# A change to a kernel

A Trainium2 kernel in raw Bass. Each change is traced through the code before it is run; then its result is given, and at the end why.

## The inputs

From the reference program:

~~~python
D_MODEL = 1024
BATCH = 1
SEQ = 1024
DEPTH = 1
DEC_BATCH = 8
DEC_SEQ = 4
PAST_LEN = 1024
PAGE_SIZE = 128
PLE_DIM = 256
GROUP_W = D_MODEL // 4
CONV_W = 3
POOL_WINDOWS = (2, 4, 8, 16)
POOL_GW = GROUP_W // len(POOL_WINDOWS)
POOL_BUF = max(POOL_WINDOWS) - 1
DSA_HEADS = 4
DSA_HD = GROUP_W // DSA_HEADS
IDX_HEADS = 8
IDX_HD = 64
IDX_SCALE = IDX_HEADS ** -0.5 * IDX_HD ** -0.5
TOPK_MAX = 256
DIFF_HEADS = 4
DIFF_VD = GROUP_W // DIFF_HEADS
DIFF_QD = DIFF_VD // 2
D_FF = 2816
Q_BLOCK = 128
EPS = 1e-6
SPLIT_SIZES = (GROUP_W, GROUP_W, GROUP_W,
               GROUP_W,
               DSA_HEADS * DSA_HD, DSA_HD, DSA_HD,
               IDX_HEADS * IDX_HD, IDX_HEADS, IDX_HD,
               DIFF_HEADS * 2 * DIFF_QD, DIFF_HEADS * 2 * DIFF_QD, DIFF_HEADS * DIFF_VD)
D_IN = sum(SPLIT_SIZES)
kernel_name = 'hymba_style_hybrid_decode_step'
~~~

The reference program's inputs, by name, type and shape:

~~~text
x_prompt: float32 [1, 1024, 1024]
x_sample: float32 [8, 4, 1024]
state_conv_a: float32 [1, 8, 2, 256]
state_pool: float32 [1, 8, 15, 256]
state_ffn: float32 [1, 8, 2, 2816]
cache_c_k: float32 [80, 1, 128, 64]
cache_c_v: float32 [80, 1, 128, 64]
cache_c_idx: float32 [80, 1, 128, 64]
cache_d_k: float32 [80, 1, 128, 4, 64]
cache_d_v: float32 [80, 1, 128, 4, 64]
page_table: int32 [8, 8]
p_prompt: float32 [1, 1, 1024, 256]
p_sample: float32 [1, 8, 4, 256]
norm_mix: float32 [1, 1024]
w_in: float32 [1, 1024, 2760]
conv_a: float32 [1, 3, 256]
pool_maps: float32 [1, 4, 64, 64]
pool_scale: float32 [1, 256]
diff_lambda: float32 [1, 4, 32]
diff_subln: float32 [1, 64]
w_out: float32 [1, 1024, 1024]
norm_ffn: float32 [1, 1024]
w_gate: float32 [1, 1024, 2816]
w_up: float32 [1, 1024, 2816]
conv_ffn: float32 [1, 3, 2816]
w_down: float32 [1, 2816, 1024]
norm_ple: float32 [1, 1024]
w_ple_gate: float32 [1, 1024, 1024]
w_ple: float32 [1, 256, 1024]
norm_final: float32 [1024]
~~~

## The kernel

This version passes the check below. Parts that the changes do not touch are left out, as marked.

~~~python
import math
from contextlib import ExitStack
import numpy as np
import concourse.bass as bass
from concourse import mybir
P = 128
D = 1024
KC = D // P
SEQ, DB, DT = 1024, 8, 4
NS = DB * DT
NT = SEQ + NS
TC = NT // 3
QT = SEQ // P
PAST, PAGE = 1024, 128
NPG = PAST // PAGE
NK = PAST + NS
# ... lines 17 to 19 left out
TOPK = 256
HD = 64
# ... lines 22 to 27 left out
BIG = 1e30
GB, GC, GH, PV = 0, 2, 4, 6
KA, KB, QI, CQ, DK, DQ, CV, DV = 8, 9, 10, 14, 16, 18, 20, 21
# ... lines 31 to 37 left out
TILES = list(range(TOPK // P, QT))
SC_AT = {i: sum((j + 1) * P for j in TILES if j < i) for i in TILES}
# ... lines 40 to 45 stand in the diff
def layout(pieces):
    at, out = 0, {}
    for name, n in pieces:
        out[name] = (at, n)
        at += n
# ... lines 51 to 62 stand in the diff
            return ctx.enter_context(nc.sbuf_tensor(name, shape, dt))
        def sem(name):
            return ctx.enter_context(nc.semaphore(name))
        arena_at = (nc.sbuf_base + 31) // 32 * 32
        arena = sb("arena", [P, 2 * KC * NT])
# ... lines 68 to 70 left out
        def carve(n):
            taken[0] += n
            assert taken[0] <= 2 * KC * NT
            return arena[:, taken[0] - n:taken[0]]
        vtok = carve((QT + 1) * 384).rearrange("p (t f) -> p t f", f=384)
        SC = carve(SC_N)
        YF = carve(SC_N)
        YY = YF.bitcast(u16)
        y_hi, y_lo = YY[:, 0:SC_N], YY[:, SC_N:2 * SC_N]
        kring = carve(2 * NPG * PAGE).rearrange("p (s g c) -> p s g c", s=2, c=PAGE)
# ... lines 81 to 87 stand in the diff
        cf = carve(4)
        rs4 = carve(20)
        lamw = carve(4)
        CP = carve(P)
# ... lines 92 to 99 left out
        pages = sb("pages", [P, 3 * 2 * KC * P])
# ... lines 101 to 107 left out
        TN = sb("TN", [P, 3, NT])
        small = sb("small", [P, 40])
        ps = [ctx.enter_context(nc.psum_tensor(f"ps{j}", [P, 4, 512], f32)) for j in range(2)]
        def c_(name, rows=P):
            at, n = CONST[name]
            return cst[0:rows, at:at + n]
# ... lines 114 to 116 left out
        class Chain:
            def __init__(self, eng, name):
                self.eng, self.sem, self.n = eng, sem(name), 0
            def link(self, ins):
# ... lines 121 to 126 stand in the diff
        ones_set = sem("ones_set")
        w_raw = [sem("w_raw0"), sem("w_raw1")]
# ... lines 129 to 135 left out
        def split_lo(dve, n, slot):
            dve.wait_ge(w_hi, n + 1)
            nc.vector.tensor_tensor(wl[:, slot], wr[:, slot], wh[:, slot].bitcast(f32), ALU.subtract).then_inc(w_lo, 1)
# ... lines 139 to 144 left out
        class Norm:
            def __init__(self, name, src, gain, split=True):
                self.src, self.gain, self.split = src, p_(gain), split
                self.sq, self.sum, self.stat = sem(name + "_squares"), sem(name + "_sums"), sem(name + "_stat")
# ... lines 149 to 151 left out
            def act(self, act, ready):
                for k in range(KC):
                    ready(act, k)
                    if k >= 3:
                        act.wait_ge(self.sum, k - 2)
                    dst = TN[:, 0] if k == 0 else TN[:, 1 + k % 2]
                    nc.scalar.activation(dst, self.src(k), ACT.Square).then_inc(self.sq, 1)
# ... lines 159 to 162 left out
                if self.split:
                    for k in range(KC):
                        act.wait_ge(self.xn, k + 1)
                        nc.scalar.activation(xh[:, k], TN[:, 1 + k % 2], ACT.Copy).then_inc(self.hi, 1)
            def dve(self, dve):
                for k in range(1, KC):
                    dve.wait_ge(self.sq, k + 1)
                    if k > 1:
                        dve.wait_ge(self.sum, k - 1)
                    nc.vector.tensor_tensor(TN[:, 0], TN[:, 0], TN[:, 1 + k % 2], ALU.add).then_inc(self.sum, 1)
# ... lines 173 to 178 left out
                for k in range(KC):
# ... lines 180 to 183 left out
                    if self.split:
                        dve.wait_ge(self.hi, k + 1)
                        nc.vector.tensor_tensor(xl[:, k], TN[:, 1 + k % 2], xh[:, k].bitcast(f32),
                                                ALU.subtract).then_inc(self.lo, 1)
# ... lines 188 to 195 left out
            def pe(self, pe):
                pe.wait_ge(self.sum, KC - 1)
# ... lines 198 to 221 left out
            last.then_inc(w_used, 1)
        relu = TN[:, 0:2]
# ... lines 224 to 233 stand in the diff
        idx_mm, idx_relu, idx_acc = sem("idx_product"), sem("idx_relu"), sem("idx_sum")
        d_mixed, maps_mm, maps_cp = sem("pool_input"), sem("pool_mapped"), sem("pool_copied")
        lam_sum, lam_exp = sem("lambda_sums"), sem("lambda_exps")
        IDX = [(i, h) for i in TILES for h in range(IDXH)]
        def causal(i):
            return CM[:, SEQ - (i + 1) * P:SEQ]
        def scores(j):
            if j < len(TILES):
                i = TILES[j]
                return SC_AT[i], (i + 1) * P, P
            return SC_S, NK, NS
# ... lines 245 to 255 stand in the diff
            return sum(maps_of(a) for a in range(n)) + m
        def tile_no(n):
            return sum(ITEMS[a][0] in PROMPT for a in range(n)) // 4
        def sample_no(n):
            return sum(ITEMS[a][0] not in PROMPT for a in range(n))
        def ends_tile(n):
            return ITEMS[n][0] in PROMPT and ITEMS[n][2] == 3
# ... lines 263 to 265 left out
        exp_done = sem("exponentials")
        combined = sem("maps_combined")
        p_tr = sem("probs_transposed")
        p_cp = sem("probs_copied")
# ... lines 270 to 273 left out
        yt_ready = sem("tile_output")
        o_tr = sem("tile_transposed")
        o_cp = sem("tile_stored")
        def flat(pair, rows=slice(0, P)):
# ... lines 278 to 287 left out
        def pe_idx(pe):
            for u, (i, h) in enumerate(IDX):
                if u >= 2:
                    pe.wait_ge(idx_relu, u - 1)
                half = slice(HD * (h % 2), HD * (h % 2) + HD)
                keys = KA if h % 2 else KB
                S = (i + 1) * P
# ... lines 295 to 308 left out
        def pe_logits(pe, n):
            kind, i, h = ITEMS[n]
            for m in range(maps_of(n)):
# ... lines 312 to 315 left out
                if kind in PROMPT:
                    S = (i + 1) * P
                    if kind == "diff":
                        r = HD * (h % 2) + 32 * m
                        part, q, k = slice(r, r + 32), DQ + h // 2, DK + h // 2
                    else:
                        part, q, k = slice(HD * (h % 2), HD * (h % 2) + HD), CQ + h // 2, KB if h % 2 else KA
# ... lines 323 to 347 left out
        def pe_outputs(pe, n):
            kind, i, h = ITEMS[n]
            pe.wait_ge(p_cp, n + 1)
            pt = PT[:, n % 2]
            if kind in PROMPT:
                if h == 0 and tile_no(n) >= 2:
                    pe.wait_ge(o_cp, tile_no(n) - 1)
                v = P + HD * h if kind == "diff" else 0
                for b in range(i + 1):
# ... lines 357 to 362 stand in the diff
                        if kind == "sdiff":
                            v = diff_pages(i, g // 4)[:, g % 4, 256 + c * P:256 + (c + 1) * P] if g < NPG else vtok[0:NS, QT, P + c * P:P + (c + 1) * P]
# ... lines 365 to 370 left out
        def pe_transposes(pe, n):
            kind, i, h = ITEMS[n]
# ... lines 373 to 386 left out
        def pe_item(pe, n):
# ... lines 388 to 393 left out
            if 0 <= n - 4 < NI and ends_tile(n - 4):
                tile = tile_no(n - 4)
                pe.wait_ge(yt_ready, tile + 1)
# ... lines 397 to 404 left out
        def act_idx(act):
            for u, (i, h) in enumerate(IDX):
                S = (i + 1) * P
                act.wait_ge(idx_mm, u + 1)
                if u >= 2:
                    act.wait_ge(idx_acc, u - 1)
                nc.scalar.activation(relu[:, u % 2, 0:S], flat(u % 2)[:, 0:S], ACT.Relu, scale=IDX_SCALE).then_inc(idx_relu, 1)
# ... lines 412 to 424 left out
        def act_item(act, n):
            if 0 <= n - 2 < NI and ITEMS[n - 2][0] not in PROMPT:
                kind, i, h = ITEMS[n - 2]
# ... lines 428 to 430 left out
                else:
                    o = bank(5)[0:HD, 0:32].rearrange("p (b h t) -> p h b t", b=2, h=4)
                    for h in range(4):
                        half = slice(HD * (h % 2), HD * (h % 2) + HD)
                        last = nc.scalar.activation(samples(Z[half, GH + h // 2])[:, 2 * i:2 * i + 2], o[:, h], ACT.Copy)
                last.then_inc(so_cp, 1)
            if n < NI:
                kind, i, h = ITEMS[n]
                act.wait_ge(neg_max, n + 1)
                prompt = kind in PROMPT
                rows, S = (P, (i + 1) * P) if prompt else (32, NK)
                for m in range(maps_of(n) if prompt else 1):
                    col = 2 * (n % 2) + m
                    p = Pb[0:rows, n % 2, m, 0:S]
                    last = nc.scalar.activation(p, p, ACT.Exp, bias=nm[0:rows, col:col + 1], scale=SCALE[kind], accum_out=sm[0:rows, col:col + 1])
                last.then_inc(exp_done, 1)
            if 0 <= n - 1 < NI:
                kind, i, h = ITEMS[n - 1]
# ... lines 449 to 455 left out
                        last = nc.scalar.activation(pt[:, b * P:b * P + w], bank(4 + b // 4)[:, 0:w], ACT.Copy)
                else:
# ... lines 458 to 463 stand in the diff
                act.wait_ge(o_tr, tile + 1)
                for j in range(2):
                    src = bank(6 + tile % 2)[:, 256 + j * P:256 + (j + 1) * P]
                    dst = Z[:, (PV if kind == "diff" else GH) + j, i * P:(i + 1) * P]
# ... lines 468 to 474 stand in the diff
                if u:
                    dve.wait_ge(idx_acc, u)
# ... lines 477 to 482 stand in the diff
            Us, Ts = (a[:, 2 + SEQ:n].rearrange("p (b t) -> p b t", t=6) for a in (U, T))
            st = p_("st_conv").rearrange("p (c b t) -> p c b t", c=2, t=2)[:, c]
            w = p_("conv_a")[:, 3 * c:3 * c + 3]
            tok = lambda slot: Z[:, slot, SEQ:NT].rearrange("p (b t) -> p b t", t=DT)
# ... lines 487 to 533 left out
        def dve_lambda(dve, link):
# ... lines 535 to 537 left out
            nc.vector.tensor_tensor_reduce(out=small[:, 0:32], in0=lp[:, 64:96], in1=lp[:, 96:128], scale=1.0, scalar=0.0,
                                           op0=ALU.mult, op1=ALU.add, accum_out=lamw[:, 1:2]).then_inc(lam_sum, 1)
            dve.wait_ge(lam_exp, 1)
            link(nc.vector.tensor_tensor(small[:, 32:33], lamw[:, 3:4], lamw[:, 2:3], ALU.subtract))
# ... lines 542 to 621 stand in the diff
            if n >= 2:
                dve.wait_ge(p_tr, n - 1)
            for m in range(maps_of(n)):
                u = unit(n, m)
                dve.wait_ge(qk_mm, u + 1)
                src, top = flat(u % 2), mx[:, c + m:c + m + 1]
                if kind in PROMPT:
                    S = (i + 1) * P
                    mask = causal(i) if kind == "diff" or i not in TILES else SC[:, SC_AT[i]:SC_AT[i] + S]
                    last = nc.vector.tensor_tensor_reduce(out=Pb[:, n % 2, m, 0:S], in0=src[:, 0:S], in1=mask, scale=1.0,
                                                          scalar=-3e38, op0=ALU.add, op1=ALU.max, accum_out=top)
                elif m == 1 and kind == "sdiff":
                    last = nc.vector.tensor_tensor_reduce(out=Pb[0:32, n % 2, 0, PAST:NK], in0=src[0:32, 0:NS],
                                                          in1=c_("dmask", NS)[:, i * NS:(i + 1) * NS], scale=1.0,
                                                          scalar=-3e38, op0=ALU.add, op1=ALU.max, accum_out=top[0:32])
                else:
                    at, w = (PAST, NS) if m else (0, PAST)
                    last = nc.vector.tensor_scalar(Pb[0:32, n % 2, 0, at:at + w], src[0:32, 0:w], 0.0, -3e38, ALU.add, ALU.max,
                                                   accum_out=top[0:32])
                last.then_inc(row_max, 1)
            dve.wait_ge(row_max, unit(n) + maps_of(n))
            k = maps_of(n)
            if kind not in PROMPT:
                link(nc.vector.tensor_tensor(mx[0:32, c:c + 1], mx[0:32, c:c + 1], mx[0:32, c + 1:c + 2], ALU.max))
# ... lines 646 to 670 stand in the diff
            dve.wait_ge(pv_mm, n + 1)
            if tile >= 1:
# ... lines 673 to 680 stand in the diff
                dve.wait_ge(head_rstd, tile + 1)
# ... lines 682 to 697 stand in the diff
        ka_new, dk_new = ex[:, 768:800], ex[:, 800:864].rearrange("p (c t) -> p c t", c=2)
        kflat = kring.rearrange("p s g c -> p (s g c)")
# ... lines 700 to 702 left out
        def diff_pages(b, half):
            at = (b % 2) * NPG * 512 + half * 2048
            x = pages[:, at:at + 2048] if at < 6144 else kflat[:, 0:2048]
            return x.rearrange("p (g c) -> p g c", c=512)
        def dsa_pages(j, b):
            at = ((j % 2) * 2 + b) * NPG * 192
# ... lines 709 to 715 stand in the diff
        pt_in = sem("page_table_loaded")
        zeroed, copied, wcol_mm, wsel_set = sem("sample_zeroed"), sem("sample_copied"), sem("wcol_product"), sem("wsel_set")
        sidx_mm, sidx_relu, sscore_mm, sscored = sem("sidx_product"), sem("sidx_relu"), sem("sscore_product"), sem("sample_scored")
        dsq, dsum_mm, dmean, drstd, dy = sem("dhead_squares"), sem("dhead_sums"), sem("dhead_means"), sem("dhead_rstd"), sem("dhead_out")
        COLS = [(0, 512), (512, 512), (1024, NS)]
        def load_page(sp, dst, src_of, no, done):
            page = sp.value_load(ptab[0:1, bass.ds(no, 1)], min_val=0, max_val=d["c_pages"].shape[0] - 1)
            sp.dma_start(dst, src_of(bass.ds(page, 1))).then_inc(done, 16)
        def sp_idx_pages(sp):
            sp.wait_ge(pt_in, 16)
            sp.wait_ge(w_used, NZ)
            for b in range(DB):
                if b >= 2:
                    sp.wait_ge(sidx_mm, b - 1)
# ... lines 730 to 732 left out
        def item_no(kind, i):
            return ITEMS.index((kind, i, 0))
        def sp_diff_pages(sp):
# ... lines 736 to 741 stand in the diff
                    load_page(sp, diff_page(b, g), lambda i: d["d_pages"][i].rearrange("o p c -> p (o c)"), b * NPG + g, d_in[b % 2])
        def sp_dsa_pages(sp):
            sp.wait_ge(pv_mm, item_no("sdiff", DB - 1) + 1)
            for j in range(DB // 2):
                if j >= 2:
                    sp.wait_ge(pv_mm, item_no("sdsa", j - 2) + 1)
# ... lines 748 to 751 left out
        def act_sample_copies(act):
            act.wait_ge(zeroed, 1)
            act.wait_ge(outs_stored, 16 * 7)
            for h in range(IDXH):
                half = slice(HD * (h % 2), HD * (h % 2) + HD)
                last = nc.scalar.activation(qis[HD:P, :, h], samples(Z[half, QI + h // 2]), ACT.Copy)
            last.then_inc(copied, 1)
            for h in range(4):
                half = slice(HD * (h % 2), HD * (h % 2) + HD)
# ... lines 761 to 764 left out
            for c in range(2):
                for r in range(4):
                    part = slice(32 * r, 32 * r + 32)
# ... lines 768 to 771 left out
            nc.scalar.activation(dk_new, Z[:, DK:DK + 2, SEQ:NT], ACT.Copy).then_inc(copied, 1)
# ... lines 773 to 776 left out
        def dve_wsel(dve, link):
            dve.wait_ge(wcol_mm, 1)
            for g in range(2):
                link(nc.vector.tensor_tensor_reduce(out=small[:, 20:28], in0=bank(7)[:, 8 * g:8 * g + 8], in1=c_("hsel"), scale=1.0,
                                                    scalar=0.0, op0=ALU.mult, op1=ALU.add, accum_out=wcol[:, g:g + 1]))
                nc.vector.tensor_scalar(wsel[:, g], c_(f"sel{g}"), wcol[:, g:g + 1], None, ALU.mult).then_inc(wsel_set, 1)
        def pe_sidx(pe, b):
            pe.wait_ge(k_in[b % 2], 16 * NPG * (b // 2 + 1))
            if b == 0:
                pe.wait_ge(copied, 1)
                pe.wait_ge(maps_cp, 2)
                pe.wait_ge(v_cp, QT + 1)
# ... lines 789 to 808 left out
        def dve_sscore(dve):
            dve.wait_ge(sscore_mm, 1)
            for j, (a, w) in enumerate(COLS[:2]):
                nc.vector.tensor_copy(SC[0:NS, SC_S + a:SC_S + a + w], bank(j)[0:NS, 0:w])
            nc.vector.tensor_tensor(SC[0:NS, SC_S + PAST:SC_N], bank(2)[0:NS, 0:NS], c_("newmask", NS), ALU.add).then_inc(sscored, 1)
        TAIL = FIRST_DSA + 4
# ... lines 815 to 828 stand in the diff
            for c in range(2):
                nc.vector.scalar_tensor_tensor(Z[:, PV + c, SEQ:NT], od[:, 32 * c:32 * c + 32], subln[:, :],
                                               orstd[:, 32 * c:32 * c + 32], ALU.mult, ALU.mult).then_inc(dy, 1)
        def pool_sdiff_tail(pool):
            pool.wait_ge(dmean, 1)
            nc.gpsimd.tensor_tensor(orstd, omean, neghalf[:, 0:1].to_broadcast([P, 64]), ALU.pow).then_inc(drstd, 1)
        def pe_sdiff_tail(pe):
            pe.wait_ge(dsq, 1)
            nc.tensor.matmul(bank(5)[:, 0:64], c_("headones"), osqs, start=True, stop=True).then_inc(dsum_mm, 1)
        H = Z[:, 8:16]
# ... lines 839 to 871 left out
        def act_mixers(act):
            act.wait_ge(dy, 2)
            act.wait_ge(so_cp, sample_no(NI))
            act.wait_ge(o_cp, 2 * QT)
            for k in range(KC):
                nc.scalar.activation(xh[:, k], Z[:, k], ACT.Copy).then_inc(y_hi_cp, 1)
        def dve_mixers(dve):
            for k in range(KC):
                dve.wait_ge(y_hi_cp, k + 1)
                nc.vector.tensor_tensor(xl[:, k], Z[:, k], xh[:, k].bitcast(f32), ALU.subtract).then_inc(y_lo_cp, 1)
        def pool_reload(pool):
            pool.wait_ge(pv_mm, NI)
            for k in range(KC):
                pool.dma_start(H[:, k], d["xT"][k]).then_inc(x_again[k], 16)
        def pe_out(pe):
            pe.wait_ge(y_lo_cp, KC)
            for m in range(KC):
                n = W_OUT + m
                pe.wait_ge(w_lo, n + 1)
# ... lines 891 to 900 stand in the diff
        def act_out(act):
# ... lines 902 to 906 left out
        def dve_out(dve):
            for m in range(KC):
                dve.wait_ge(w_used, W_OUT + m + 1)
                dve.wait_ge(x_again[m], 16)
                nc.vector.tensor_tensor(by_bank(H[:, m]), by_bank(H[:, m]), ps[(W_OUT + m) % 2][:, 0:3, 0:TC], ALU.add).then_inc(h_out, 1)
# ... lines 912 to 919 left out
        def pe_gate_up(pe, g):
            for f in (2 * g, 2 * g + 1):
# ... lines 922 to 925 left out
                block_product(n).then_inc(w_used, 1)
# ... lines 927 to 929 left out
                block_product(n + 1).then_inc(w_used, 1)
# ... lines 931 to 965 left out
        def act_down(act, g):
            for half in range(2):
                act.wait_ge(d_mm, g * KC * 3 + 12 * (half + 1))
                if down_block(g) + half + 2 < NW:
                    hi_next(act, down_block(g) + half + 2)
        def dve_gate_up(dve, link, g):
            for f in (2 * g, 2 * g + 1):
# ... lines 973 to 985 left out
                nc.vector.scalar_tensor_tensor(v[:, 0:EXT - 2], e[:, 2:EXT], w[:, 2:3], v[:, 0:EXT - 2], ALU.mult, ALU.add).then_inc(g_conv, 1)
# ... lines 987 to 997 left out
        def dve_down(dve, g):
            for m in range(KC):
                for c in range(3):
# ... lines 1001 to 1004 left out
                    cols = H[:, m, c * TC:(c + 1) * TC]
# ... lines 1006 to 1078 left out
        def _(sp):
# ... lines 1080 to 1100 left out
            with sp.Fori((W_OUT + 1) // 2, NW // 2) as j:
                for n, slot in ((2 * j + 1, 1), (2 * j + 2, 0)):
                    sp.wait_ge(w_lo, n - 1)
                    load_block(n, slot)
            sp_store(sp)
            for a in range(2):
                sp.wait_ge(y_rows[a], 16 * KC // 2)
        @block.gpsimd
        def _(pool):
# ... lines 1110 to 1119 left out
            for dst, src in outs:
                pool.dma_start(dst, src).then_inc(outs_stored, 16)
            for tile in range(QT):
                pool.wait_ge(ss_ready, tile + 1)
                nc.gpsimd.tensor_tensor(rs4[:, 16:20], rs4[:, 12:16], neghalf[:, 0:4], ALU.pow).then_inc(head_rstd, 1)
# ... lines 1125 to 1179 left out
        def _(dve):
# ... lines 1181 to 1185 left out
            for n in range(2):
                split_lo(dve, n, n)
# ... lines 1188 to 1194 stand in the diff
                    dve_conv(dve, link, n - 13)
                if n in (15, 17):
                    dve_pool(dve, link, (n - 15) // 2)
            dve.wait_ge(outs_stored, 16 * 7)
            dve.wait_ge(v_cp, QT + 1)
            nc.vector.memset(ex[:, 0:768], 0.0).then_inc(zeroed, 1)
            dve.wait_ge(masks_set, 2)
            nc.vector.tensor_scalar(CP, CM[:, SEQ - P:SEQ], BIG, None, ALU.add)
# ... lines 1203 to 1216 stand in the diff
            for n in (W_OUT, W_OUT + 1):
                split_lo(dve, n, n % 2)
# ... lines 1219 to 1233 left out
        def _(pe):
# ... lines 1235 to 1247 left out
            pe.wait_ge(v_cp, QT + 1)
# ... lines 1249 to 1291 left out
def constants():
    c = np.zeros((P, CONST_N), np.float32)
    def put(name, a):
        at, n = CONST[name]
        c[0:a.shape[0], at:at + n] = a
# ... lines 1297 to 1314 left out
    put("inv_w", 1.0 / win)
    cnt = np.minimum(win[:, :, None], np.arange(1, 17)[None, None])
    put("inv_cnt", (1.0 / cnt).reshape(P, 32))
    valid = np.stack([i * P + row + 1 for i in TILES] + [PAST + row % DT + 1], 1)
# ... lines 1319 to 1324 stand in the diff
    def put(name, a):
        at, n = PARAM[name]
        p[0:a.shape[0], at:at + n] = a.reshape(a.shape[0], n)
    put("g_mix", i["norm_mix"][0].reshape(KC, P).T)
# ... lines 1329 to 1334 left out
    put("subln", np.tile(i["diff_subln"][0], 2)[:, None])
# ... lines 1336 to 1395 left out
~~~

## The check

Each version is built for the chip and then run in the instruction-level simulator with its race detector on. The run must end, and the outputs must be finite and agree with the reference within bounds. A version can fail by a data race, a semaphore race, a deadlock, NaN or inf, wrong values, a read of memory that it has not written, or a refusal by the build. The simulator fills memory that was never written with NaN and refuses most reads of bytes that still belong to an earlier tile.

## Change 1, to the kernel above

~~~diff
--- before.py
+++ after.py
@@ -40,6 +40,8 @@
 SC_S = sum((j + 1) * P for j in TILES)
 SC_N = SC_S + NK
 NTOP = len(TILES) + 1
+ACT_TOP = [NTOP - 2, NTOP - 3, NTOP - 4]
+DVE_TOP = [NTOP - 1, 0, 2, 1]
 NW = NZ + KC + 3 * FC + 2 + KC
 OUTS = {"y": (KC, P, NT), "st_mix": (P, 2, 1 + DB, 17), "st_ffn": (P, FC, 1 + DB, 2), "c_k": (HD, NT), "c_v": (HD, NT),
         "c_idx": (HD, NT), "d_k": (2, P, NT), "d_v": (2, P, NT)}
@@ -51,12 +53,13 @@
     return out, at
 CONST, CONST_N = layout([("ident", P), ("hsel", 8), ("sel0", 32), ("sel1", 32), ("e0", P), ("e1", P),
                          ("rep", P), ("newmask", NS), ("dmask", DB * NS), ("lam_a", 1), ("lam_b", 1),
-                         ("inv_w", 2), ("inv_cnt", 32), ("headones", P), ("kneg", NTOP), ("kdiff", NTOP)])
+                         ("inv_w", 2), ("inv_cnt", 32), ("headones", P), ("kneg", NTOP), ("kdiff", NTOP), ("kmul", NTOP), ("kadd", NTOP)])
 PARAM, PARAM_N = layout([("g_mix", KC), ("g_ffn", KC), ("g_ple", KC), ("g_final", KC), ("conv_a", 6),
                          ("pool_scale", 2), ("conv_ffn", FC * 3), ("subln", 1), ("lam", P),
                          ("maps", 2 * P), ("st_conv", 2 * DB * 2), ("st_pool", 2 * DB * 15)])
 def build(nc, d):
-    f32, f32r, i32, u16 = mybir.dt.float32, mybir.dt.float32r, mybir.dt.int32, mybir.dt.uint16
+    f32, f32r, i32 = mybir.dt.float32, mybir.dt.float32r, mybir.dt.int32
+    u16, bf16 = mybir.dt.uint16, mybir.dt.bfloat16
     ALU, ACT, AX = mybir.AluOpType, mybir.ActivationFunctionType, mybir.AxisListType
     with ExitStack() as ctx:
         def sb(name, shape, dt=f32):
@@ -81,7 +84,7 @@
         qis = carve(IDXH * NS).rearrange("p (b h t) -> p b h t", b=DB, h=IDXH)
         wsel = carve(2 * NS).rearrange("p (g t) -> p g t", g=2)
         wcol = carve(2)
-        tk = carve(12 * NTOP).rearrange("p (a j) -> p a j", j=NTOP)
+        tk = carve(13 * NTOP).rearrange("p (a j) -> p a j", j=NTOP)
         mx = carve(4)
         nm = carve(4)
         sm = carve(4)
@@ -121,6 +124,12 @@
                 self.n += 1
                 ins.then_inc(self.sem, 1)
                 self.eng.wait_ge(self.sem, self.n)
+            def mark(self, ins):
+                self.n += 1
+                ins.then_inc(self.sem, 1)
+                return self.n
+            def until(self, mark):
+                self.eng.wait_ge(self.sem, mark)
         s_const = sem("constants_loaded")
         outs_stored = sem("outputs_stored")
         x_loaded = [sem(f"x_loaded{k}") for k in range(KC)]
@@ -224,10 +233,11 @@
         CM = TN[:, 2, 0:SEQ]
         Pb = Z[:, QI:QI + 4].rearrange("p (a b) t -> p a b t", a=2)
         PT = Z[:, CV:CV + 2]
-        junk = [TN[:, 0, a * NT // 2:(a + 1) * NT // 2].bitcast(u16) for a in range(2)]
-        ones16 = TN[:, 0, NT // 2:NT].bitcast(u16)
-        ot, osq, yt = (TN[:, 1, a * 256:(a + 1) * 256] for a in range(3))
         scratch = TN[:, :, :].rearrange("p a t -> p (a t)")
+        junk = [scratch[:, 0:528].bitcast(u16), scratch[:, 528:784].bitcast(u16)]
+        act_junk = scratch[:, 784:1296].bitcast(bf16)
+        ones16 = scratch[:, 528:1056].bitcast(u16)
+        ot, osq, yt = (scratch[:, 1344 + a * 256:1600 + a * 256] for a in range(3))
         samples = lambda a: a[:, SEQ:NT].rearrange("p (b t) -> p b t", t=DT)
         v_tr, v_cp = sem("v_transposed"), sem("v_copied")
         masks_set = sem("masks_set")
@@ -245,11 +255,12 @@
         ITEMS = []
         for i in range(QT):
             ITEMS += [("diff", i, h) for h in range(4)] + [("sdiff", i, 0)]
-        for i in range(QT):
-            ITEMS += [("dsa", i, h) for h in range(4)] + ([("sdsa", i // 2, 0)] if i % 2 else [])
+        pairs = iter(range(DB // 2))
+        for i in [*range(1, QT), 0]:
+            ITEMS += [("dsa", i, h) for h in range(4)] + ([("sdsa", next(pairs), 0)] if i in (1, 3, 5, 6) else [])
         NI = len(ITEMS)
         PROMPT = ("diff", "dsa")
-        FIRST_DSA = ITEMS.index(("dsa", 0, 0))
+        FIRST_DSA = ITEMS.index(("dsa", 1, 0))
         def maps_of(n):
             return 1 if ITEMS[n][0] == "dsa" else 2
         def unit(n, m=0):
@@ -357,6 +368,8 @@
                     last = nc.tensor.matmul(bank(6 + tile_no(n) % 2)[:, h * HD:(h + 1) * HD], pt[:, b * P:(b + 1) * P],
                                             vtok[:, b, v:v + HD], start=b == 0, stop=b == i)
             else:
+                if (kind, i) == ("sdsa", 0):
+                    pe.wait_ge(dmean, 1)
                 for c in range(2):
                     for g in range(NPG + 1):
                         rows = P if g < NPG else NS
@@ -458,6 +471,8 @@
                     nc.scalar.activation(pt[:, 0:NPG * 32], bank(4)[:, 0:NPG * 32], ACT.Copy)
                     last = nc.scalar.activation(pt[0:NS, NPG * 32:NPG * 32 + 32], bank(4)[0:NS, NPG * 32:NPG * 32 + 32], ACT.Copy)
                 last.then_inc(p_cp, 1)
+            if bit_of(n):
+                act_counts(act, n)
             if 0 <= n - 4 < NI and ends_tile(n - 4):
                 kind, i, h = ITEMS[n - 4]
                 tile = tile_no(n - 4)
@@ -468,7 +483,7 @@
                     last = nc.scalar.activation(dst, src, ACT.Copy, scale=subln[:, :] if kind == "diff" else 1.0)
                 last.then_inc(o_cp, 1)
         subln = sb("subln", [P, 1])
-        def dve_idx(dve):
+        def dve_idx(dve, link):
             for u, (i, h) in enumerate(IDX):
                 at, S = SC_AT[i], (i + 1) * P
                 dve.wait_ge(idx_relu, u + 1)
@@ -477,6 +492,10 @@
                 before = causal(i) if h == 0 else SC[:, at:at + S]
                 nc.vector.scalar_tensor_tensor(SC[:, at:at + S], relu[:, u % 2, 0:S], vtok[:, i, HD + h:HD + h + 1], before,
                                                ALU.mult, ALU.add).then_inc(idx_acc, 1)
+                if i > TILES[0] and h % 2:
+                    if h == 1:
+                        dve.wait_ge(idx_acc, u - h)
+                    top_sign(dve, link, TILES.index(i) - 1, h // 2)
         def dve_conv(dve, link, c):
             n = 2 + SEQ + DB * 6
             U, T = scratch[:, 0:n], scratch[:, n:2 * n]
@@ -542,80 +561,122 @@
             link(nc.vector.tensor_scalar(small[:, 32:33], small[:, 32:33], -LAM_INIT, None, ALU.add))
             nc.vector.tensor_scalar(subln[:, :], p_("subln"), 1.0 - LAM_INIT, None, ALU.mult)
             link(nc.vector.scalar_tensor_tensor(small[:, 33:34], c_("lam_b"), small[:, 32:33], c_("lam_a"), ALU.mult, ALU.add))
-        CNT, POS, SGN, KK, THI, CAND, GE, TLO, NEED, TMAG, THR = range(11)
+        CNT, POS, SGN, KK, THI, CAND, GE, TLO, NEED, TMAG, THR, RANK, NBIAS = range(13)
         def col(a, j=None, rows=P):
             return tk[0:rows, a] if j is None else tk[0:rows, a, j:j + 1]
-        def count(j, src, scalar, op, out=None):
+        def count(j, src, scalar, op, out):
             at, S, rows = scores(j)
-            out = junk[0][0:rows, 0:S] if out is None else out
             scalar = scalar if type(scalar) is float else col(scalar, j, rows)
             return nc.vector.tensor_scalar(out, src[0:rows, at:at + S], scalar, 0.0, op, ALU.add, accum_out=col(CNT, j, rows))
         counted = sem("counted")
+        cand_set = sem("candidate_set")
+        act_counted = sem("act_counted")
         counts = [0]
-        def top_prepare(dve, link):
-            link(nc.vector.memset(tk[:, :, :], 0.0))
-            for j in range(NTOP):
-                link(count(j, SC, 0.0, ALU.is_ge))
-            link(nc.vector.tensor_scalar(col(POS), col(CNT), float(TOPK), None, ALU.is_ge))
-            link(nc.vector.tensor_scalar(col(SGN), col(POS), 2.0, -1.0, ALU.mult, ALU.add))
-            link(nc.vector.tensor_tensor(col(KK), col(POS), c_("kdiff"), ALU.mult))
-            link(nc.vector.tensor_tensor(col(KK), col(KK), c_("kneg"), ALU.add))
-            y = TN[:, 0]
-            for j in range(NTOP):
-                at, S, rows = scores(j)
-                link(nc.vector.tensor_scalar(y[0:rows, 0:S], SC[0:rows, at:at + S], col(SGN, j, rows), 0.0, ALU.mult, ALU.max))
+        def top_sign(dve, link, j, part):
+            at, S, rows = scores(j)
+            y = pages[:, 4096:4096 + S]
+            k = lambda a: col(a, j, rows)
+            if part == 0:
+                link(count(j, SC, 0.0, ALU.is_ge, pages[0:rows, 5152:5152 + (S + 1) // 2].bitcast(u16)[:, 0:S]))
+                link(nc.vector.tensor_scalar(k(POS), k(CNT), float(TOPK), None, ALU.is_ge))
+            elif part == 1:
+                nc.vector.tensor_scalar(k(SGN), k(POS), 2.0, -1.0, ALU.mult, ALU.add)
+                link(nc.vector.tensor_tensor(k(KK), k(POS), c_("kdiff")[0:rows, j:j + 1], ALU.mult))
+                link(nc.vector.tensor_tensor(k(KK), k(KK), c_("kneg")[0:rows, j:j + 1], ALU.add))
+            elif part == 2:
+                link(nc.vector.tensor_scalar(y[0:rows, 0:S], SC[0:rows, at:at + S], k(SGN), 0.0, ALU.mult, ALU.max))
                 w, seen = (P, CP) if rows == P else (NS, newcp)
                 link(nc.vector.tensor_tensor(y[0:rows, S - w:S], y[0:rows, S - w:S], seen[0:rows, :], ALU.min))
+            else:
                 halves = y.bitcast(u16)
                 nc.vector.tensor_copy(y_hi[0:rows, at:at + S], halves[0:rows, 1:2 * S:2])
-                link(nc.vector.tensor_copy(y_lo[0:rows, at:at + S], halves[0:rows, 0:2 * S:2]))
-        def top_bit(dve, link, src, T, b):
-            link(nc.vector.tensor_scalar(col(CAND), col(T), float(2 ** b), None, ALU.add))
-            for j in range(NTOP):
-                count(j, src, CAND, ALU.is_ge, out=junk[j % 2][0:scores(j)[2], 0:scores(j)[1]]).then_inc(counted, 1)
+                nc.vector.tensor_copy(y_lo[0:rows, at:at + S], halves[0:rows, 0:2 * S:2]).then_inc(signed, 1)
+        signed = sem("magnitudes_set")
+        HI_BITS = range(1, 16)
+        TIES = range(16, 18)
+        LO_BITS = range(18, 34)
+        MASKS = {34: NTOP - 1} | {35 + j: j for j in range(NTOP - 1)}
+        def bit_of(n):
+            if n in HI_BITS:
+                return y_hi, THI, 15 - n
+            if n in LO_BITS:
+                return y_lo, TLO, 33 - n
+            return None
+        def bits_before(n):
+            return sum(a in HI_BITS or a in LO_BITS for a in range(n))
+        def ranks(dve, link):
+            link(nc.vector.tensor_tensor(col(RANK), col(KK), c_("kmul"), ALU.mult))
+            link(nc.vector.tensor_tensor(col(RANK), col(RANK), c_("kadd"), ALU.add))
+        def top_compare(dve, n):
+            dve.wait_ge(counted, counts[0])
+            dve.wait_ge(act_counted, len(ACT_TOP) * (bits_before(n) + 1))
+            return nc.vector.tensor_tensor(col(GE), col(CNT), col(RANK), ALU.is_ge)
+        def top_take(dve, n):
+            src, T, b = bit_of(n)
+            return nc.vector.scalar_tensor_tensor(col(T), col(GE), float(2 ** b), col(T), ALU.mult, ALU.add)
+        def top_candidate(dve, n):
+            src, T, b = bit_of(n)
+            return nc.vector.tensor_scalar(col(CAND), col(T), float(2 ** b), None, ALU.add)
+        def top_bias(dve):
+            nc.vector.tensor_scalar(col(NBIAS), col(CAND), -1.0, 0.5, ALU.mult, ALU.add).then_inc(cand_set, 1)
+        def top_counts(dve, n):
+            src, T, b = bit_of(n)
+            for t, j in enumerate(DVE_TOP):
+                at, S, rows = scores(j)
+                if t >= 2:
+                    dve.wait_ge(counted, counts[0] - 1)
+                count(j, src, CAND, ALU.is_ge, junk[t % 2][0:rows, 0:S]).then_inc(counted, 1)
                 counts[0] += 1
-                dve.wait_ge(counted, counts[0] - (j < NTOP - 1))
-            link(nc.vector.tensor_tensor(col(GE), col(CNT), col(KK), ALU.is_ge))
-            link(nc.vector.scalar_tensor_tensor(col(T), col(GE), float(2 ** b), col(T), ALU.mult, ALU.add))
-        def top_middle(dve, link):
-            for j in range(NTOP):
+        def act_counts(act, n):
+            src, T, b = bit_of(n)
+            act.wait_ge(cand_set, bits_before(n) + 1)
+            for t, j in enumerate(ACT_TOP):
                 at, S, rows = scores(j)
-                link(count(j, y_hi, THI, ALU.is_gt))
+                before = bits_before(n) * len(ACT_TOP) + t
+                if before:
+                    act.wait_ge(act_counted, before)
+                nc.scalar.activation(act_junk[:, 0:S], src[:, at:at + S], ACT.Sign, bias=col(NBIAS, j),
+                                     accum_out=col(CNT, j)).then_inc(act_counted, 1)
+        def top_ties(dve, link, n):
+            tiles = range(4) if n == TIES[0] else range(4, NTOP)
+            for j in tiles:
+                at, S, rows = scores(j)
+                link(count(j, y_hi, THI, ALU.is_gt, junk[0][0:rows, 0:S]))
                 last = nc.vector.scalar_tensor_tensor(y_lo[0:rows, at:at + S], y_hi[0:rows, at:at + S], col(THI, j, rows),
                                                       y_lo[0:rows, at:at + S], ALU.is_equal, ALU.mult)
             link(last)
-            link(nc.vector.tensor_tensor(col(KK), col(KK), col(CNT), ALU.subtract))
-        def top_finish(dve, link):
+            if n == TIES[-1]:
+                link(nc.vector.tensor_tensor(col(KK), col(KK), col(CNT), ALU.subtract))
+                ranks(dve, link)
+        def top_thresholds(dve, link):
             nc.vector.memset(ones16, 1.0)
             bits = col(TMAG).bitcast(u16)
             nc.vector.tensor_copy(bits[:, 1:2 * NTOP:2], col(THI))
             link(nc.vector.tensor_copy(bits[:, 0:2 * NTOP:2], col(TLO)))
             link(nc.vector.tensor_tensor(col(THR), col(TMAG), col(SGN), ALU.mult))
-            for j in range(NTOP):
-                at, S, rows = scores(j)
-                count(j, SC, THR, ALU.is_gt, out=y_hi[0:rows, at:at + S])
-                last = nc.vector.tensor_scalar(y_lo[0:rows, at:at + S], SC[0:rows, at:at + S], col(THR, j, rows), None, ALU.is_equal)
-            link(last)
-            link(nc.vector.tensor_scalar(col(NEED), col(CNT), -1.0, float(TOPK), ALU.mult, ALU.add))
-            for j in range(NTOP):
-                at, S, rows = scores(j)
-                cols = (slice(0, rows), slice(at, at + S))
-                link(nc.vector.tensor_tensor_scan(junk[0][0:rows, 0:S], ones16[0:rows, 0:S], y_lo[cols], 0.0, ALU.mult, ALU.add))
-                link(nc.vector.scalar_tensor_tensor(y_lo[cols], junk[0][0:rows, 0:S], col(NEED, j, rows), y_lo[cols],
-                                                    ALU.is_le, ALU.mult))
-                link(nc.vector.scalar_tensor_tensor(SC[cols], y_hi[cols], -1.0, y_lo[cols], ALU.add, ALU.add))
-                link(nc.vector.tensor_scalar(SC[cols], SC[cols], BIG, None, ALU.mult))
+        def top_mask(dve, link, j):
+            at, S, rows = scores(j)
+            cols = (slice(0, rows), slice(at, at + S))
+            count(j, SC, THR, ALU.is_gt, out=y_hi[cols])
+            link(nc.vector.tensor_scalar(y_lo[cols], SC[cols], col(THR, j, rows), None, ALU.is_equal))
+            nc.vector.tensor_scalar(col(NEED, j, rows), col(CNT, j, rows), -1.0, float(TOPK), ALU.mult, ALU.add)
+            link(nc.vector.tensor_tensor_scan(junk[0][0:rows, 0:S], ones16[0:rows, 0:S], y_lo[cols], 0.0, ALU.mult, ALU.add))
+            link(nc.vector.scalar_tensor_tensor(y_lo[cols], junk[0][0:rows, 0:S], col(NEED, j, rows), y_lo[cols], ALU.is_le, ALU.mult))
+            link(nc.vector.scalar_tensor_tensor(SC[cols], y_hi[cols], -1.0, y_lo[cols], ALU.add, ALU.add))
+            link(nc.vector.tensor_scalar(SC[cols], SC[cols], BIG, None, ALU.mult))
         def top_step(dve, link, n):
             if n == 0:
-                top_prepare(dve, link)
-            elif n < 16:
-                top_bit(dve, link, y_hi, THI, 15 - n)
-            elif n == 16:
-                top_middle(dve, link)
-            elif n < 33:
-                top_bit(dve, link, y_lo, TLO, 32 - n)
-            elif n == 33:
-                top_finish(dve, link)
+                for j in (NTOP - 2, NTOP - 1):
+                    for part in range(4):
+                        top_sign(dve, link, j, part)
+                dve.wait_ge(signed, NTOP)
+                ranks(dve, link)
+            elif n in TIES:
+                top_ties(dve, link, n)
+            elif n in MASKS:
+                if n == min(MASKS):
+                    top_thresholds(dve, link)
+                top_mask(dve, link, MASKS[n])
         def dve_maxima(dve, link, n):
             kind, i, h = ITEMS[n]
             c = 2 * (n % 2)
@@ -646,25 +707,52 @@
                 k = 1
             rows = P if kind in PROMPT else 32
             nc.vector.tensor_scalar(nm[0:rows, c:c + k], mx[0:rows, c:c + k], -SCALE[kind], None, ALU.mult).then_inc(neg_max, 1)
-        def dve_combine(dve, link, n):
-            kind, i, h = ITEMS[n]
-            S, c = (i + 1) * P, 2 * (n % 2)
-            dve.wait_ge(exp_done, n + 1)
+        def sum_col(n):
+            return 4 * (tile_no(n) % 2) + ITEMS[n][2]
+        def dve_item(dve, chain, n):
+            link = chain.link
+            if n < NI:
+                dve_maxima(dve, link, n)
+            kind, i, h = ITEMS[n - 1] if 0 <= n - 1 < NI else (None, 0, 0)
+            S, c = (i + 1) * P, 2 * ((n - 1) % 2)
+            if kind:
+                dve.wait_ge(exp_done, n)
             if kind == "diff":
-                link(nc.vector.reciprocal(cf[:, c:c + 2], sm[:, c:c + 2]))
-                p0, p1 = (Pb[:, n % 2, m, 0:S] for m in range(2))
-                nc.vector.tensor_scalar(p0, p0, cf[:, c:c + 1], None, ALU.mult)
-                link(nc.vector.tensor_tensor(cf[:, c + 1:c + 2], cf[:, c + 1:c + 2], small[:, 32:33], ALU.mult))
+                a = sum_col(n - 1)
+                nc.vector.reciprocal(rs4[:, a:a + 1], sm[:, c:c + 1])
+                inverse = chain.mark(nc.vector.reciprocal(cf[:, c + 1:c + 2], sm[:, c + 1:c + 2]))
+            last_bit = bit_of(n - 1)
+            if last_bit:
+                compared = chain.mark(top_compare(dve, n - 1))
+            if kind == "diff":
+                chain.until(inverse)
+                ratio = chain.mark(nc.vector.scalar_tensor_tensor(cf[:, c + 1:c + 2], cf[:, c + 1:c + 2], sm[:, c:c + 1],
+                                                                  small[:, 32:33], ALU.mult, ALU.mult))
+            if last_bit:
+                chain.until(compared)
+                taken_bit = chain.mark(top_take(dve, n - 1))
+            if kind == "diff":
+                chain.until(ratio)
+                p0, p1 = (Pb[:, (n - 1) % 2, m, 0:S] for m in range(2))
                 nc.vector.scalar_tensor_tensor(p0, p1, cf[:, c + 1:c + 2], p0, ALU.mult, ALU.add).then_inc(combined, 1)
             elif kind == "dsa":
-                a = 4 * (i % 2) + h
+                a = sum_col(n - 1)
                 nc.vector.reciprocal(rs4[:, a:a + 1], sm[:, c:c + 1]).then_inc(combined, 1)
-            else:
-                k, p = cf[0:32, c:c + 1], Pb[0:32, n % 2, 0, 0:NK]
+            elif kind:
+                k, p = cf[0:32, c:c + 1], Pb[0:32, (n - 1) % 2, 0, 0:NK]
                 link(nc.vector.reciprocal(k, sm[0:32, c:c + 1]))
                 if kind == "sdiff":
                     link(nc.vector.tensor_tensor(k, k, small[0:32, 33:34], ALU.mult))
                 nc.vector.tensor_scalar(p, p, k, None, ALU.mult).then_inc(combined, 1)
+            if last_bit:
+                chain.until(taken_bit)
+            if bit_of(n):
+                link(top_candidate(dve, n))
+                top_bias(dve)
+                top_counts(dve, n)
+            if 0 <= n - 3 < NI and ends_tile(n - 3):
+                dve_tile_output(dve, link, n - 3)
+            top_step(dve, link, n)
         def dve_tile_output(dve, link, n):
             kind, i, h = ITEMS[n]
             tile = tile_no(n)
@@ -673,8 +761,10 @@
                 dve.wait_ge(o_tr, tile)
             heads = lambda x: x.rearrange("p (h d) -> p h d", d=HD)
             o = heads(bank(6 + tile % 2)[:, 0:256])
+            a = 4 * (tile % 2)
+            inverse = rs4[:, a:a + 4].unsqueeze(2).to_broadcast([P, 4, HD])
             if kind == "diff":
-                link(nc.vector.tensor_copy(heads(ot), o))
+                link(nc.vector.tensor_tensor(heads(ot), o, inverse, ALU.mult))
                 link(nc.vector.tensor_tensor(osq, ot, ot, ALU.mult))
                 link(nc.vector.tensor_reduce(rs4[:, 8:12], heads(osq), AX.X, ALU.add))
                 nc.vector.tensor_scalar(rs4[:, 12:16], rs4[:, 8:12], 1.0 / HD, EPS, ALU.mult, ALU.add).then_inc(ss_ready, 1)
@@ -682,16 +772,7 @@
                 nc.vector.tensor_tensor(heads(yt), heads(ot), rs4[:, 16:20].unsqueeze(2).to_broadcast([P, 4, HD]),
                                         ALU.mult).then_inc(yt_ready, 1)
             else:
-                a = 4 * (i % 2)
-                nc.vector.tensor_tensor(heads(yt), o, rs4[:, a:a + 4].unsqueeze(2).to_broadcast([P, 4, HD]),
-                                        ALU.mult).then_inc(yt_ready, 1)
-        def dve_item(dve, link, n):
-            if n < NI:
-                dve_maxima(dve, link, n)
-            if 0 <= n - 1 < NI:
-                dve_combine(dve, link, n - 1)
-            if 0 <= n - 3 < NI and ends_tile(n - 3):
-                dve_tile_output(dve, link, n - 3)
+                nc.vector.tensor_tensor(heads(yt), o, inverse, ALU.mult).then_inc(yt_ready, 1)
         ex = Z[:, DV + 1]
         qcz = ex[0:HD, 0:256].rearrange("p (b r) -> p b r", r=32)
         qdz = ex[:, 256:768].rearrange("p (c b r) -> p c b r", c=2, r=32)
@@ -709,7 +790,7 @@
             return pages[:, at:at + NPG * 192].rearrange("p (g c) -> p g c", c=192)
         so = Z[:, GH + 1, 512:1024].rearrange("p (b c) -> p b c", b=DB)
         od, osqs, omean, orstd = (Z[:, GH, 512 + 64 * a:576 + 64 * a] for a in range(4))
-        srelu = YF[:, 0:2 * NK].rearrange("p (g k) -> p g k", g=2)
+        srelu = PT
         k_in = [sem("idx_pages0"), sem("idx_pages1")]
         d_in = [sem("diff_pages0"), sem("diff_pages1")]
         c_in = [sem("dsa_pages0"), sem("dsa_pages1")]
@@ -736,6 +817,7 @@
             for b in range(DB):
                 if b == 1:
                     sp.wait_ge(sidx_mm, DB)
+                    sp.wait_ge(signed, NTOP)
                 if b >= 2:
                     sp.wait_ge(pv_mm, item_no("sdiff", b - 2) + 1)
                 for g in range(NPG):
@@ -815,14 +897,15 @@
         def act_sdiff_tail(act):
             act.wait_ge(dsum_mm, 1)
             nc.scalar.activation(omean, bank(5)[:, 0:64], ACT.Identity, bias=eps[:, :], scale=1.0 / HD).then_inc(dmean, 1)
-        def dve_sdiff_sum(dve, link):
+        def dve_sdiff_sum(dve, chain):
             dve.wait_ge(so_cp, DB)
             O = so.rearrange("p b (c r) -> p c b r", c=2)
             o = od.rearrange("p (c b t) -> p c b t", c=2, t=DT)
             for h in range(4):
                 c, half = h // 2, slice(HD * (h % 2), HD * (h % 2) + HD)
-                last = nc.vector.tensor_tensor(o[half, c], O[half, c, :, 8 * h:8 * h + 4], O[half, c, :, 8 * h + 4:8 * h + 8], ALU.add)
-            link(last)
+                added = chain.mark(nc.vector.tensor_tensor(o[half, c], O[half, c, :, 8 * h:8 * h + 4],
+                                                           O[half, c, :, 8 * h + 4:8 * h + 8], ALU.add))
+            chain.until(added)
             nc.vector.tensor_tensor(osqs, od, od, ALU.mult).then_inc(dsq, 1)
         def dve_sdiff_out(dve):
             dve.wait_ge(drstd, 1)
@@ -891,10 +974,11 @@
                 if m >= 2:
                     pe.wait_ge(h_out, m - 1)
                 block_product(n).then_inc(w_used, 1)
-        def block_product(n):
+        def block_product(n, pe=None, ready=None):
             slot = n % 2
-            for c in range(3):
-                for k in range(KC):
+            for k, c in [(k, c) for k in range(KC) for c in range(3)] if ready else [(k, c) for c in range(3) for k in range(KC)]:
+                    if ready and c == 0:
+                        pe.wait_ge(ready, k + 1)
                     last = three_pass(ps[slot][:, c, 0:TC], lambda w: w[:, slot, k], lambda x: x[:, k, c * TC:(c + 1) * TC],
                                       k == 0, k == KC - 1)
             return last
@@ -1188,7 +1272,8 @@
             with dve.Fori(1, 6) as j:
                 for slot in range(2):
                     split_lo(dve, 2 * j + slot, slot)
-            link = Chain(dve, "dve_chain").link
+            chain = Chain(dve, "dve_chain")
+            link = chain.link
             for n in range(12, NZ):
                 split_lo(dve, n, n % 2)
                 if n in (13, 14):
@@ -1203,14 +1288,13 @@
             link(nc.vector.tensor_scalar(newcp, c_("newmask"), BIG, None, ALU.add))
             dve_lambda(dve, link)
             dve_wsel(dve, link)
-            dve_idx(dve)
+            link(nc.vector.memset(tk[:, :, :], 0.0))
+            dve_idx(dve, link)
             dve_sscore(dve)
             for n in range(NI + 5):
-                dve_item(dve, link, n)
-                if n < FIRST_DSA:
-                    top_step(dve, link, n)
+                dve_item(dve, chain, n)
                 if n == TAIL:
-                    dve_sdiff_sum(dve, link)
+                    dve_sdiff_sum(dve, chain)
                 if n == TAIL + 2:
                     dve_sdiff_out(dve)
             dve_mixers(dve)
@@ -1319,6 +1403,11 @@
     kneg = valid - TOPK + 1
     put("kneg", kneg)
     put("kdiff", TOPK - kneg)
+    by_act = np.isin(np.arange(NTOP), ACT_TOP)
+    put("kmul", np.broadcast_to(np.where(by_act, 2.0, 1.0), (P, NTOP)))
+    kadd = np.where(by_act, [-(i + 1.0) * P for i in TILES] + [0.0], np.zeros((P, 1)))
+    kadd[NS:, -1] = 1.0
+    put("kadd", kadd)
     return c
 def parameters(i):
     p = np.zeros((P, PARAM_N), np.float32)
~~~

### Trace

1. Hunks in order.
- `ACT_TOP`/`DVE_TOP` split the threshold counts.
- `CONST` gains `kmul`, `kadd`.
- `tk` grows from 12 to 13 columns.
- `Chain` gains `mark`/`until`.
- Junk buffers, `ones16`, `ot/osq/yt` move inside `scratch` (TN).
- DSA tiles run 1..7,0, with samples after 1, 3, 5, 6.
- PE waits `dmean` before sdsa 0.
- ACT runs `act_counts`.
- Sign and magnitude work moves into `dve_idx`, using `pages` from 4096.
- Bit search, ties and masks are rescheduled; combine becomes a lazy normalisation through `rs4`.
- `srelu` moves to `PT`; SP waits `signed`.
- `block_product` gets optional arguments; `tk` is cleared earlier.

2. Sizes. TILES is 2..7, so NTOP is 7. `scores` widths are 384, 512, 640, 768, 896, 1024 for j 0..5, and 1056 on 32 rows for j=6. DVE order 6,0,2,1: j=6 takes junk[0] (528 f32 = 1056 u16), j=0 junk[1] (512 u16), j=2 junk[0], j=1 needs 512 in junk[1], exact. ACT takes j 5,4,3, at most 1024 bf16 in 784:1296. `ot` starts at 1344 and `yt` ends at 2112, where CM begins. `ones16` 528:1056 overlaps junk[1] and act_junk, checked in step 7.

3. Arena. vtok 3456, SC 5280, YF 5280, kring 2048, qis 256, wsel 64, wcol 2, tk 91, mx to lamw 40, CP 128 make 16645 of 16896. Growth is 7 elements. Some carves are left out, so the total cannot be closed, but the growth is small; CONST adds 56 bytes per partition.

4. Does `top_sign` inside `dve_idx` read finished scores? At u for tile i, h=1, all earlier units are covered by `dve.wait_ge(idx_acc, u)`. Parts 0..3 fall at h=1,3,5,7 for j 0..4. Each RAW (CNT, POS, KK, y) has a link; SGN is unlinked, but two linked DVE instructions follow it on the FIFO queue. Part 3 reads y; the next tile writes y in part 2, after part 0's links. At n=0, j=5 and 6 follow `dve_maxima(0)`, whose `row_max` wait comes from a later DVE instruction than the last score write.

5. Pages region. y spans 4096..5152, its count junk up to 5680, within 6144. PE reads of weights precede `idx_mm`, which feeds relu and then DVE. Sample 0's diff pages fill 0..4096. Sample 1 lands at 4096 only after `sp.wait_ge(signed, NTOP)`. Increments: five in `dve_idx`, two at n=0, total 7. Sample 1's item is n=9, so no cycle appears. The index page destination is left out; the kring name and the `sidx_mm` wait before kflat reuse fit it.

6. Are `tk` bytes free when cleared before `dve_idx`? They lie in the old activation arena. The same DVE stream already passed `v_cp, QT+1`, and the V transposes come after PE's projections. Closed.

7. ACT and DVE handshake. n=1: CAND=2^14, linked; NBIAS=0.5-CAND raises `cand_set` to 1; ACT waits `bits_before(1)+1`=1 and makes 3 increments. DVE step 2 waits counted 4 and act_counted 3. n=15: 14 bits precede, so act_counted 45. n=18: bits_before 15, cand_set 16. n=33: cand_set 31, and step 34 waits act_counted 93 before `top_thresholds` writes ones16. This also protects CNT, CAND and NBIAS from reuse. At t=2 DVE waits base+1, so the first junk[0] write is done; the same holds for junk[1] at t=3.

8. Arithmetic. Sign(x-CAND+0.5) on integers sums to 2c-S, compared against 2K-S: kmul 2, kadd -(i+1)*128 match. 65535 with a half is exact in fp32. For j=6 rows 32 and up, CNT and KK stay 0 and kadd 1 keeps GE at 0. Bits 14..0 for n 1..15 and 15..0 for n 18..33 cover the magnitude. Ties recompute CNT for all seven tiles with true counts, subtract, then call `ranks` again. ScalarE may read u16, and the [P,1] fp32 bias is legal.

9. Could the new waits form a cycle? ACT step n waits cand_set(n), raised in DVE step n after combine(n-1). Of DVE step n, ACT's p_cp(n-1) needs only that combine. DVE's counts do not wait on ACT; DVE step n+1 waits ACT step n's counts. Tile output(n-3) needs pv_mm and o_tr of older steps. No cycle in the printed parts.

10. Combine. ratio = (1/s1)*s0*small32; P0+ratio*P1 is then scaled by 1/s0 at tile output, which equals the old value. `inverse`, `ratio` and `taken_bit` are each awaited before use; the in-order queue makes `until` on an older mark sound. rs4 columns use `tile_no % 2` on both sides, and tile t+2 writes after tile t's output. ACT rewrites sm only after a later `neg_max`. `ot` takes one PSUM input.

11. Masks. j=6 at 34, j=0..5 at 35..40. FIRST_DSA is 40: tile 1 at 40..43 uses causal, sdsa 0 is 44, tile 2 begins at 45. All are finished in time. Count and equality finish at one link; NEED is followed by the linked scan before use. Whether PE waits for the sdsa mask is left out, but logits(44) come after row-max pacing past step 34.

12. Tail. TAIL=44. sdiff 7 is item 39, so so_cp 8 arrives near ACT step 41. `od` and `so` occupy columns 512 upward of GH; tile 4 is stored at step 61, tile 1 at 47 in columns 128..255. Bank 5: dsum product, ACT read, then sdsa 0 outputs at PE step about 46, guarded by `pe.wait_ge(dmean, 1)`. Could that wait lock? `pe_sdiff_tail` must be issued before outputs(44); its place in the PE loop is left out. A place at TAIL+1 works with DVE's wait at TAIL+2. This remains open.

13. `srelu = PT` has shape [128,2,1056], equal to [P,2,NK]. Slots CV, DV are overwritten after ACT waited `zeroed` (which implies v_cp) and `outs_stored`. PT's first probability write follows p_tr, issued on PE after the score products. The wcol product's operands are left out.

14. `block_product` without `ready` keeps c outer, k inner. SP's dsa waits use `item_no`, and `next(pairs)` yields 0..3 in order. Bank 5 use by transposes of tiles 4 and up beside sdsa outputs depends on left-out waits; near the tail only tiles 1 and 2 run, which use bank 4.

15. Weighing: no fault was found in printed lines. The riskiest access is sdsa 0 writing bank 5 close to the sdiff tail, closed against a race by `pe.wait_ge(dmean, 1)`; its residual risk is a deadlock from unseen placement. The forecast is a pass.

Verdict before the run: it passes the check (chance of passing: 80 in 100).

### Result

The version passed the check.

## Why change 1 passed

A near version failed with a data race:

~~~text
PsumBankConflict: PSUM bank conflict (core 0): PE WRITE(ps1) and the earlier Activation READ(ps1) both use PSUM bank 5, partitions 0-31, and nothing orders them: the earlier instruction is Activation instruction #426 and engine PE is only synchronized with Activation instructions through #425.
Prior Instruction I-3755 : ACT Activation wait:S[dhead_sums]>=1 out=[dt.float32@Z_set+4864:[[24288, 128], [1, 64]]] in=[dt.float32@ps1_set+512:[[2048, 128], [1, 64]], dt.float32@eps_set:[[1, 128], [1, 1]], 0.015625, 0] func=ActivationFunctionType.Identity  update:S[dhead_means]++1
[cut]
~~~

From that version to this one:

~~~diff
--- before.py
+++ after.py
@@ -369,4 +369,6 @@
                                             vtok[:, b, v:v + HD], start=b == 0, stop=b == i)
             else:
+                if (kind, i) == ("sdsa", 0):
+                    pe.wait_ge(dmean, 1)
                 for c in range(2):
                     for g in range(NPG + 1):
~~~

The riskiest point is PSUM bank 5 around the sdiff tail. `act_sdiff_tail` reads `bank(5)[:, 0:64]` and signals `dmean`. ACT's sample copy for sdsa also reads `bank(5)`, so the sdsa outputs land there. The new order puts sdsa 0 at item 44, straight after dsa tile 1 (40 to 43). With the old order it was item 48. `TAIL = FIRST_DSA + 4` is 44 in both, so the old order had four more items between the tail and this write. Their waits likely supplied the ordering; that was not run in isolation.

This version adds `pe.wait_ge(dmean, 1)` before sdsa 0's first output matmul. The near version differs only by lacking it. Its message names ACT instruction #426, waiting on `dhead_sums` and updating `dhead_means`: exactly the tail's Identity read at ps1+512, bank 5. PE was synchronized only through #425. The PE write is not printed; it is likely an sdsa 0 output matmul, since a wait placed there cures it.

The rule is in the message and in the PSUM page of the Trainium skill: two engines must not access one bank and quadrant at the same time, and the page counts any addresses there. The increment sits on the reading activation itself, so the wait means the read has completed. Much of the rest of the rescheduling holds through `cand_set`, `act_counted`, `signed` and the chain marks.

The trace in hindsight. The forecast was right. Step 12 decided it, and step 15 named the very access that the near version's message reports, with the line that closes it. Steps 3, 5, 6, 11, 12, 13 and 14 leaned partly on left-out lines: the arena total, the index page destination, the projections before the V transposes, what orders the sdsa mask for PE, the place of `pe_sdiff_tail` in the PE loop, the wcol operands, and the waits on bank 5 transposes. Step 9's freedom from cycles covered printed parts only. The pass settles step 12's deadlock doubt and the arena fit for this build, and shows no race in the simulator for the others. It says nothing about a run on the chip.

To carry over. When work items are reordered so that one comes sooner after a side computation sharing its PSUM bank and quadrant, check that the writing engine waits, directly or through another engine that has waited, on the semaphore carried by the last read there or by a later compute instruction or drain of the reading engine, since the waits of the items once in between may have been the ordering.
